# A change to a kernel

A Trainium2 kernel in Tile for eight cores. Each change is traced through the code before it is run; then its result is given, and at the end why.

## The inputs

From the reference program:

~~~python
D_MODEL = 2048
BATCH = 1
SEQ = 512
DEPTH = 1
CHUNK = 64
D_MIX = D_MODEL
SB_HEADS = 8
SB_HEAD_DIM = 128
SB_WIDTH = SB_HEADS * SB_HEAD_DIM
SB_BLOCK = 128
SG_GROUPS = 8
SG_WIDTH = D_MIX - SB_WIDTH
SG_GROUP_DIM = SG_WIDTH // SG_GROUPS
SG_BLOCK = 128
IN_WIDTH = 3 * SB_WIDTH + 2 * SG_WIDTH
PEER_HEADS = 8
PEER_N_KEYS = 128
PEER_N_EXPERTS = PEER_N_KEYS * PEER_N_KEYS
PEER_KEY_DIM = 128
PEER_TOPK = 16
PEER_TOKEN_BLOCK = 128
RMS_EPS = 1e-6
kernel_name = 'hybrid_stickbreak_gmlp_peer'
_drawn_inputs = setup_float32
def setup_float32(seed: int = 0) -> dict:
    key = jax.random.key(0)
    ks = jax.random.split(key, 16)
    f32 = jnp.float32
    nrm = lambda k, shape, scale: jax.random.normal(k, shape, f32) * scale
    gain = lambda k, shape: 1.0 + 0.02 * jax.random.normal(k, shape, f32)
    return {
        'x': jax.random.normal(ks[0], (BATCH, SEQ, D_MODEL), f32),
        'norm_mix': gain(ks[1], (DEPTH, D_MODEL)),
        'w_in': nrm(ks[2], (DEPTH, D_MODEL, IN_WIDTH), D_MODEL ** -0.5),
        'q_norm': gain(ks[3], (DEPTH, SB_HEAD_DIM)),
        'k_norm': gain(ks[4], (DEPTH, SB_HEAD_DIM)),
        'sg_norm': gain(ks[5], (DEPTH, SG_GROUPS, SG_GROUP_DIM)),
        'sg_w': nrm(ks[6], (DEPTH, SG_GROUPS, SG_BLOCK, SG_BLOCK), SG_BLOCK ** -0.5),
        'sg_b': 1.0 + 0.1 * jax.random.normal(ks[7], (DEPTH, SG_GROUPS, SG_BLOCK), f32),
        'out_norm_sb': gain(ks[8], (DEPTH, SB_WIDTH)),
        'out_norm_sg': gain(ks[9], (DEPTH, SG_WIDTH)),
        'w_out': nrm(ks[10], (DEPTH, D_MIX, D_MODEL), D_MIX ** -0.5),
        'norm_ffn': gain(ks[11], (DEPTH, D_MODEL)),
        'peer_w_query': nrm(ks[12], (DEPTH, D_MODEL, PEER_HEADS * 2 * PEER_KEY_DIM), D_MODEL ** -0.5),
        'peer_sub_keys': nrm(ks[13], (DEPTH, 2, PEER_N_KEYS, PEER_KEY_DIM), PEER_KEY_DIM ** -0.5),
        'peer_u': nrm(ks[14], (DEPTH, PEER_N_EXPERTS, D_MODEL), D_MODEL ** -0.5),
        'peer_v': nrm(ks[15], (DEPTH, PEER_N_EXPERTS, D_MODEL), PEER_HEADS ** -0.5),
    }
def setup_float32(seed=0):
    import zlib
    import numpy as np
    out = dict(_drawn_inputs(seed))
    spreads = {}
    factors = {'q_norm': 5.451,
     'k_norm': 5.368,
     'sg_norm': 4.2,
     'out_norm_sb': 3.449,
     'out_norm_sg': 3.451,
     'norm_ffn': 3.034}
    for name, (base, spread) in spreads.items():
        noise = np.random.default_rng([zlib.crc32(name.encode()), seed]).standard_normal(out[name].shape)
        drawn = base * np.exp(spread * noise) if base else spread * noise
        out[name] = __import__('jax').numpy.asarray(drawn.astype(out[name].dtype))
    for name, factor in factors.items():
        out[name] = (out[name] * factor).astype(out[name].dtype)
    return out
def setup_inputs():
    return {k: jnp.asarray(v).astype(jnp.bfloat16) for k, v in setup_float32(0).items()}
~~~

## The kernel

This version passes the check below. Parts that the changes do not touch are left out, as marked.

~~~python
from contextlib import ExitStack
import concourse.bass as bass
from concourse import mybir
from concourse.masks import make_identity
BF = mybir.dt.bfloat16
F32 = mybir.dt.float32
U32 = mybir.dt.uint32
AF = mybir.ActivationFunctionType
ALU = mybir.AluOpType
AX = mybir.AxisListType
GROUPS = [list(range(8))]
EPS = 1e-6
NEG = -3.0e38
KB = 1024
ET = mybir.EngineType
def input_shard_spec():
    s = ("core_a", "core_b", "hbm")
    return {
        "peer_w_query": (None, None, s),
        "peer_u": (None, s, None),
        "peer_v": (None, s, None),
        "sg_w": (None, s, None, None),
        "sg_b": (None, s, None),
        "sg_norm": (None, s, None),
        "out_norm_sb": (None, s),
        "out_norm_sg": (None, s),
    }
def kernel(tc, ins, outs):
    nc = tc.nc
    out = outs[0]
    with ExitStack() as es:
        const = es.enter_context(tc.sbuf_pool(name="const", bufs=1))
        uvp = es.enter_context(tc.sbuf_pool(name="uvp", bufs=1))
        ph = es.enter_context(tc.sbuf_pool(name="ph", bufs=1))
# ... lines 35 to 37 left out
        psu = es.enter_context(tc.psum_pool(name="psu", bufs=2))
        es.enter_context(tc.manual_schedule(engines={ET.PE, ET.DVE, ET.Activation}))
        def big(name):
            return psb.tile([128, 512], F32, name=name, tag="big")
        def tpb(name):
            return pst.tile([128, 1024], BF, name=name, tag="tp")
        def tpf(name):
            return pst.tile([128, 512], F32, name=name, tag="tp")
        def utp(name):
            return psu.tile([128, 1024], BF, name=name, tag="utp")
        def sm(shape, name, dt=F32):
            return small.tile(shape, dt, name=name, tag=name)
        pid = nc.sync.partition_id()
        xt = [ph.tile([128, 4, 512], BF, name=f"x{c}", offset=c * 4 * KB) for c in range(4)]
        prow = const.tile([16, 128], BF, name="prow")
        prowq = const.tile([2, 128], BF, name="prowq")
        prows = const.tile([3, 128], BF, name="prows")
# ... lines 55 to 57 left out
        for c in range(4):
            w_c = ph.tile([128, 4, 640], BF, name=f"win{c}", offset=40 * KB + c * 5 * KB)
            win.append(w_c)
        def load_w(c, s):
            src = wn[0, c * 512:(c + 1) * 512, bass.ds(pid * 128 + s * 1024, 128)]
            nc.sync.dma_start(out=win[c][:, :, s * 128:(s + 1) * 128], in_=src.rearrange("(k p) c -> p k c", p=128))
# ... lines 64 to 69 left out
        for s_ in (4, 3, 2):
            for c in range(4):
                load_w(c, s_)
        nc.sync.dma_start(out=prows[0:1, :], in_=ins["sg_norm"][0, :, :])
        nc.sync.dma_start(out=prows[1:2, :], in_=ins["out_norm_sb"][:, :])
        nc.sync.dma_start(out=prows[2:3, :], in_=ins["out_norm_sg"][:, :])
        nfrow = const.tile([1, 256], BF, name="nfrow")
        nc.sync.dma_start(out=nfrow[:].rearrange("o (a w) -> o a w", a=4),
                          in_=ins["norm_ffn"].rearrange("o (a w) -> o a w", a=4)[:, :, bass.ds(pid * 64, 64)])
        sgb = const.tile([1, 128], BF, name="sgb")
        nc.sync.dma_start(out=sgb[:], in_=ins["sg_b"][0, :, :])
        sgw = const.tile([128, 128], BF, name="sgw")
        nc.sync.dma_start(out=sgw[:], in_=ins["sg_w"][0, 0, :, :])
        skey = const.tile([128, 2, 128], BF, name="skey")
        nc.sync.dma_start(out=skey[:], in_=ins["peer_sub_keys"][0].rearrange("s n k -> n s k"))
        x_own = const.tile([128, 4, 256], BF, name="x_own")
# ... lines 86 to 88 left out
        zsel = const.tile([128, 15], F32, name="zsel")
        warm = const.tile([128, 512], BF, name="warm")
# ... lines 91 to 93 left out
        omask = const.tile([128, 8], F32, name="omask")
        nc.sync.dma_start(out=omask[:], in_=zsel[:, bass.ds(7 - pid, 8)])
        ident = const.tile([128, 128], BF, name="ident")
        make_identity(nc, ident[:])
        identf = const.tile([128, 128], F32, name="identf")
        make_identity(nc, identf[:])
        ones = const.tile([128, 128], BF, name="ones")
        nc.gpsimd.memset(ones[:], 1.0)
        onesf = const.tile([128, 128], F32, name="onesf")
        nc.gpsimd.memset(onesf[:], 1.0)
        negones = const.tile([128, 128], BF, name="negones")
        nc.gpsimd.memset(negones[:], -1.0)
        negtri = const.tile([128, 128], BF, name="negtri")
        nc.gpsimd.affine_select(out=negtri[:], in_=negones[:], pattern=[[-1, 128]], compare_op=ALU.is_ge,
                                fill=0.0, base=0, channel_multiplier=1)
        zeros = const.tile([128, 128], BF, name="zeros")
        nc.gpsimd.memset(zeros[:], 0.0)
        maskneg = const.tile([128, 128], BF, name="maskneg")
        nc.gpsimd.affine_select(out=maskneg[:], in_=zeros[:], pattern=[[1, 128]], compare_op=ALU.is_gt,
                                fill=-30000.0, base=0, channel_multiplier=-1)
        eps = const.tile([128, 1], F32, name="eps")
        nc.gpsimd.memset(eps[:], EPS)
        eps2 = const.tile([128, 1], F32, name="eps2")
        nc.gpsimd.memset(eps2[:], EPS * EPS)
        iota = const.tile([128, 128, 16], BF, name="iota")
        nc.gpsimd.iota(iota[:], pattern=[[1, 128], [0, 16]], base=0, channel_multiplier=0,
                       allow_small_or_imprecise_dtypes=True)
        iota16 = const.tile([128, 16, 64], BF, name="iota16")
        nc.gpsimd.iota(iota16[:], pattern=[[1, 16], [0, 64]], base=0, channel_multiplier=0,
                       allow_small_or_imprecise_dtypes=True)
        nc.scalar.preload_act_table_set("natural_log_exp_and_others")
        def rstd_act(dst, src, scale, bias=eps):
            nc.scalar.activation(dst, src, AF.Ln, scale=scale, bias=bias[:, 0:1])
            nc.scalar.activation(dst, dst, AF.Exp, scale=-0.5)
        def hilo(pay, src, o=512, n=4):
            nc.vector.tensor_copy(pay[:, o:o + n], src)
            nc.vector.tensor_tensor(out=pay[:, o + n:o + 2 * n], in0=src, in1=pay[:, o:o + n], op=ALU.subtract)
        def sumhilo(dst, allv, o=512, n=4):
            v = allv[:, :, o:o + 2 * n].rearrange("p r (h t) -> p t h r", h=2)
            nc.vector.tensor_reduce(out=dst, in_=v, axis=AX.XY, op=ALU.add)
        wP = tpf("wP")
        for _ in range(7):
# ... lines 136 to 138 left out
        gmix = const.tile([128, 16], F32, name="gmix")
# ... lines 140 to 142 left out
        junk = ph.tile([128, 512], BF, name="junk", offset=20 * KB)
        junk2 = ph.tile([128, 512], BF, name="junk2", offset=22 * KB)
        hT = ph.tile([128, 16, 512], BF, name="hT", offset=24 * KB)
        qP = big("qP")
        kP = big("kP")
        def xtr(c):
# ... lines 149 to 155 left out
            for e in range(2):
# ... lines 157 to 161 left out
                for k in range(2):
# ... lines 163 to 166 left out
                    else:
                        nc.scalar.activation(hT[:, kt, :], tp[:, k * 512:(k + 1) * 512], AF.Copy,
                                             scale=gmix[:, kt:kt + 1])
        def xmm(c, s_, p):
            for k in range(4):
                kt = c * 4 + k
                nc.tensor.matmul(p[:], win[c][:, k, s_ * 128:(s_ + 1) * 128], hT[:, kt, :], start=kt == 0, stop=kt == 15)
# ... lines 174 to 180 left out
        dge = ph.tile([128, 4, 128], BF, name="dge", offset=12 * KB)
# ... lines 182 to 186 left out
        def bcast_diag(col, n, pool, name):
            dgs = []
            for t in range(n):
                dg = pool(f"{name}dg{t}")
                nc.vector.tensor_scalar(out=dg[:], in0=identf[:], scalar1=col[:, t:t + 1], scalar2=None, op0=ALU.mult)
                dgs.append(dg)
            return dgs
        def bcast_rows(dst, dgs, name):
            p = tpf(name + "P")
            for t, dg in enumerate(dgs):
                nc.tensor.matmul(p[:, t * 128:(t + 1) * 128], onesf[:], dg[:], start=True, stop=True)
            nc.vector.tensor_copy(dst, p[:, 0:len(dgs) * 128])
        def uvt(name, slot):
            return uvp.tile([128, 2048], BF, name=name, offset=slot * 4 * KB)
        US = (0, 1, 2, 3, 4, 3, 4, 0, 1, 18, 19, 3, 4, 5, 6, 2)
        UT = (7, 8, 9, 10, 11, 12, 13, 14, 15, 16, 7, 8, 9, 10, 11, 12)
        VT = (17, 0, 1, 18, 13, 19, 3, 14, 4, 5, 6, 2, 15, 16, 7, 8)
        us = [None] * 16
        ut = [None] * 16
        wo = [None, None]
        wq = [None, None]
        def load_u(g, eng=nc.sync):
            us[g] = uvt(f"us{g}", US[g])
            src = ins["peer_u"][0, g * 128:(g + 1) * 128, :].rearrange("(m j) (a f) -> a j m f", m=4, a=4)
            dst = us[g][:].rearrange("p (m f) -> p m f", m=4)
            for a in range(4):
                eng.dma_start(out=dst[a * 32:(a + 1) * 32, :, :], in_=src[a])
        def utrans(*gs):
            for g in gs:
                ut[g] = uvt(f"ut{g}", UT[g])
                nc.vector.transpose(ut[g][:].bitcast(U32).rearrange("p (b m j) -> p b m j", b=8, m=4),
                                    us[g][:].bitcast(U32).rearrange("p (m b u) -> p b m u", m=4, b=8))
        def utv(g, i):
            return ut[g][:].rearrange("p (b e par) -> p b par e", b=8, par=2)[:, i // 2, i % 2, :]
# ... lines 221 to 230 left out
        wqs = ins["peer_w_query"][0].rearrange("(a h r u q) c -> h a u r (q c)", a=4, h=2, r=4, u=32)
        def load_wq(h):
            wq[h] = uvt(f"wq{h}", (2, 17)[h])[:].rearrange("p (r c) -> p r c", r=4)
            for a in range(4):
                nc.sync.dma_start(out=wq[h][a * 32:(a + 1) * 32, :, :], in_=wqs[h, a])
        def keep_warm(n):
            for _ in range(n):
                wk_ = utp("wk")
                nc.tensor.matmul(wk_[:].bitcast(F32), warm[:, 0:128], warm[:], start=True, stop=True)
        def wcol(kt, s, n=1):
            return win[kt // 4][:, kt % 4, s * 128:(s + n) * 128]
        with tc.sbuf_pool(name="att", bufs=1) as att:
            def projT(s_, name, kts_=range(16), p=None):
                p = p or big(name)
                for kt in kts_:
                    nc.tensor.matmul(p[:], wcol(kt, s_), hT[:, kt, :], start=kt == 0, stop=kt == 15)
                return p
            def projt(s_, name, ts=(0, 1, 2, 3), p=None):
                p = p or big(name)
                for t in ts:
                    for kt in range(16):
                        nc.tensor.matmul(p[:, t * 128:(t + 1) * 128], hT[:, kt, t * 128:(t + 1) * 128], wcol(kt, s_),
                                         start=kt == 0, stop=kt == 15)
                return p
            qsq = att.tile([128, 512], BF, name="qsq")
            ksq = att.tile([128, 512], BF, name="ksq")
# ... lines 257 to 260 left out
            gqk = const.tile([128, 2], F32, name="gqk")
# ... lines 262 to 264 left out
            kms = psu.tile([128, 512], F32, name="kms", tag="utp")
# ... lines 266 to 268 left out
            dgs = bcast_diag(rsr, 4, lambda nm: att.tile([128, 128], F32, name=nm, tag="dgx", bufs=4), "rbx")
            gP = projt(4, "gP", (0,))
            def qk2(qP_, ms, gain, name):
                rs = att.tile([128, 512], F32, name="qkrs", bufs=2)
                rstd_act(rs[:], ms[:], 1.0 / 128, eps2)
                dst = att.tile([128, 512], F32, name=name + "n")
                nc.vector.scalar_tensor_tensor(out=dst[:], in0=qP_[:], scalar=gain, in1=rs[:],
                                               op0=ALU.mult, op1=ALU.mult)
                return dst
            qn = qk2(qP, qms, gqk[:, 0:1], "q")
            kn = qk2(kP, kms, gqk[:, 1:2], "k")
            rbx = ph.tile([128, 512], F32, name="rbx", offset=17 * KB)
# ... lines 281 to 283 left out
            z2 = psu.tile([128, 512], F32, name="z2", tag="utp")
            zv = [z0[:, 0:512], z13[:, 0:384], z2[:, 0:256], z13[:, 384:512]]
            grp = [(z13, 512), (z0, 512), (z2, 256)]
            for j in (3, 1, 0, 2):
                nc.tensor.matmul(zv[j], kn[:, j * 128:(j + 1) * 128], qn[:, j * 128:512], start=j != 1, stop=True,
                                 skip_group_check=j == 1)
                nc.tensor.matmul(zv[j][:, 0:128], ident[:], maskneg[:], start=False, stop=True, skip_group_check=True)
            projt(4, "gP", (1, 2, 3), gP)
            uP = projT(3, "uP")
# ... lines 293 to 295 left out
            def nabs(i):
                z_, n = grp[i]
                ab[i] = ph.tile([128, n], F32, name=f"ab{i}", offset=i * 2 * KB)
                nc.scalar.activation(ab[i][:], z_[:, 0:n], AF.Abs)
                nc.scalar.activation(ab[i][:], ab[i][:], AF.Exp, scale=-1.0)
                nc.scalar.activation(ab[i][:], ab[i][:], AF.Ln, bias=1.0)
            def softp(i):
                z_, n = grp[i]
                f = ph.tile([128, n], F32, name=f"sp{i}", offset=6 * KB + i * 2 * KB)
                nc.vector.scalar_tensor_tensor(out=f[:], in0=z_[:, 0:n], scalar=0.0, in1=ab[i][:],
                                               op0=ALU.max, op1=ALU.add)
                sph[i] = att.tile([128, n], BF, name=f"sph{i}")
                spl[i] = att.tile([128, n], BF, name=f"spl{i}")
                nc.vector.tensor_copy(sph[i][:], f[:])
                nc.vector.tensor_tensor(out=spl[i][:], in0=f[:], in1=sph[i][:], op=ALU.subtract)
# ... lines 311 to 314 left out
            us_ = ph.tile([128, 512], F32, name="us_", offset=20 * KB)
            nc.vector.tensor_tensor(out=us_[:], in0=uP[:], in1=rbx[:], op=ALU.mult)
            uT = att.tile([128, 512], BF, name="uT")
            vg = att.tile([128, 512], F32, name="vg")
            for t in range(4):
                nc.scalar.activation(vg[:, t * 128:(t + 1) * 128], gP[:, t * 128:(t + 1) * 128], AF.Gelu,
                                     scale=rsr[:, t:t + 1])
            nc.scalar.activation(uT[:], us_[:], AF.Gelu)
            nc.scalar.preload_act_table_set("natural_log_exp_and_others")
            ssv = sm([128, 4], "ssv")
            vsq = ph.tile([128, 512], F32, name="vsq", offset=22 * KB)
# ... lines 326 to 329 left out
            vb = att.tile([128, 4, 128], BF, name="vb")
            nc.vector.tensor_tensor(out=vb[:], in0=vg[:].rearrange("p (t c) -> p t c", t=4),
                                    in1=rsv[:].unsqueeze(2).to_broadcast([128, 4, 128]), op=ALU.mult)
            vP = [None, None]
            def v_mm(t):
                h = t // 2
                if t % 2 == 0:
                    vP[h] = big(f"vP{h}")
                for kt in range(16):
                    nc.tensor.matmul(vP[h][:, (t % 2) * 128:(t % 2 + 1) * 128], hT[:, kt, t * 128:(t + 1) * 128], wcol(kt, 2),
                                     start=kt == 0, stop=kt == 15)
            v_mm(0)
            gp2 = tpb("gp2")
            nc.tensor.transpose(gp2[:, 0:3], prows[0:3, :], ident[0:3, 0:3])
            nc.tensor.transpose(gp2[:, 128:256], sgw[:], ident[:])
            nc.tensor.transpose(gp2[:, 256:384], skey[:, 0, :], ident[:])
            nc.tensor.transpose(gp2[:, 384:512], skey[:, 1, :], ident[:])
            bBp = psu.tile([128, 512], F32, name="bBp", tag="utp")
            nc.tensor.matmul(bBp[:, 0:128], ones[0:1, :], sgb[0:1, :], start=True, stop=True)
            nc.tensor.matmul(bBp[:, 128:384], ones[0:1, :], nfrow[0:1, :], start=True, stop=True)
            gains = const.tile([128, 3], F32, name="gains")
            nc.vector.tensor_copy(gains[:], gp2[:, 0:3])
            sgwT = const.tile([128, 128], BF, name="sgwT")
            nc.vector.tensor_copy(sgwT[:], gp2[:, 128:256])
            nc.vector.memset(sgwT[64:128, 0:64], 0.0)
            skT = const.tile([128, 2, 128], BF, name="skT")
            bB = const.tile([128, 384], F32, name="bB")
            def pay_y(src, gain, name, n=512):
                pay = att.tile([128, n + n // 64], BF, name=name + "pay")
                sq = att.tile([128, n], BF, name=name + "ysq")
                nc.scalar.activation(sq[:], src, AF.Square)
                nc.vector.tensor_scalar(out=pay[:, 0:n], in0=src, scalar1=gain, scalar2=None, op0=ALU.mult)
                return pay, sq
            def ss_mm(sq, name, n=512):
                sp = tpf(name + "ss")
                for t in range(n // 128):
                    nc.tensor.matmul(sp[:, t:t + 1], sq[:, t * 128:(t + 1) * 128], ones[:, 0:1], start=True, stop=True)
                return sp[:, 0:n // 128]
            hv = [[sph[1][:, 0:512], spl[1][:, 0:512]], [sph[0][:, 0:384], spl[0][:, 0:384]],
                  [sph[2][:, 0:256], spl[2][:, 0:256]], [sph[0][:, 384:512], spl[0][:, 384:512]]]
            wj = [None] * 4
            def mass(j):
                n = 512 - 128 * j
                z_ = zv[j]
                for jj in range(3, j, -1):
                    for p in range(2):
                        nc.tensor.matmul(z_[:, 128 * (jj - j):n], negones[:], hv[jj][p], start=False, stop=False,
                                         skip_group_check=True)
                for p in range(2):
                    nc.tensor.matmul(z_[:, 0:n], negtri[:], hv[j][p], start=False, stop=p == 1, skip_group_check=True)
            def weight(j):
                n = 512 - 128 * j
                wj[j] = att.tile([128, n], BF, name=f"w{j}")
                nc.scalar.activation(wj[j][:], zv[j][:, 0:n], AF.Exp)
            vv = att.tile([128, 512], BF, name="vv")
            def vv_t(t):
                nc.scalar.activation(vv[:, t * 128:(t + 1) * 128], vP[t // 2][:, (t % 2) * 128:(t % 2 + 1) * 128], AF.Copy,
                                     scale=rsr[:, t:t + 1])
            nc.scalar.copy(bB[:], bBp[:, 0:384])
            mass(3)
            mass(2)
            v_mm(1)
            mass(1)
            mass(0)
            for j in (3, 2, 1, 0):
                weight(j)
            nc.scalar.copy(skT[:].rearrange("p s n -> p (s n)"), gp2[:, 256:512])
            vv_t(0)
            vv_t(1)
            v_mm(2)
            mP = psu.tile([128, 512], F32, name="mP", tag="utp")
            for t in range(4):
                nc.tensor.matmul(mP[:, t * 128:(t + 1) * 128], vb[:, t, :], sgwT[:], start=True, stop=True)
            ysg = att.tile([128, 512], F32, name="ysg")
            nc.vector.scalar_tensor_tensor(out=ysg[:].rearrange("p (t c) -> p t c", t=4),
                                           in0=mP[:].rearrange("p (t c) -> p t c", t=4), scalar=gains[:, 0:1],
                                           in1=bB[:, 0:128].unsqueeze(1).to_broadcast([128, 4, 128]),
                                           op0=ALU.mult, op1=ALU.add)
            nc.vector.tensor_tensor(out=ysg[:], in0=ysg[:], in1=uT[:], op=ALU.mult)
            pay_sg, sq_sg = pay_y(ysg[:], gains[:, 2:3], "sg")
            v_mm(3)
            vv_t(2)
            vv_t(3)
            hilo(pay_sg, ss_mm(sq_sg, "sg"))
            utrans(0)
            yP = [big(f"yP{h}") for h in range(2)]
            for h in range(2):
                nj = 2 * h + 2
                for j in range(nj):
                    c0 = max(h * 256, j * 128)
                    nc.tensor.matmul(yP[h][:, c0 - h * 256:256], vv[:, j * 128:(j + 1) * 128],
                                     wj[j][:, c0 - j * 128:h * 256 + 256 - j * 128], start=j == 0, stop=j == nj - 1)
            sb = [pay_y(yP[h][:, 0:256], gains[:, 1:2], f"sb{h}", 256) for h in range(2)]
            keep_warm(1)
            for h in range(2):
                hilo(sb[h][0], ss_mm(sb[h][1], f"sb{h}", 256), 256, 2)
            ysg_all = ph.tile([128, 8, 520], BF, name="sgall", offset=60 * KB)
            ysb_all = [ph.tile([128, 8, 260], BF, name=f"sball{h}", offset=69 * KB + h * 4160) for h in range(2)]
            with tc.collective(replica_groups=GROUPS, shared_outs=[y_[:] for y_ in (ysg_all, *ysb_all)], sems=3) as cc:
                ag = [(ysg_all, pay_sg), (ysb_all[0], sb[0][0]), (ysb_all[1], sb[1][0])]
                inc = [cc.remote_dma_broadcast_einops(d[:], p_[:], remote_sem=sem, repeat="R p f -> S p R f")
                       for (d, p_), sem in zip(ag, cc.sems)]
                for (d, _), sem, i in zip(ag, cc.sems, inc):
                    cc.wait_inc(sem, i, acquire=[d[:]])
            utrans(1, 2)
            load_wq(0)
            load_wq(1)
            keep_warm(1)
            def ystat(rs, allv, n):
                sumhilo(rs, allv, n, n // 128)
                rstd_act(rs, rs, 1.0 / 1024)
            rs_sg = sm([128, 4], "rssg")
            rs_sb = sm([128, 4], "rssb")
            x1t = ph.tile([128, 4, 256], F32, name="x1t", offset=24 * KB)
            x1 = const.tile([128, 4, 256], BF, name="x1")
# ... lines 445 to 450 left out
            def sg_mm(t):
                xP[t] = big(f"xP{t}")
                for r in range(8):
                    nc.tensor.matmul(xP[t][:, 0:256], ysg_all[:, r, t * 128:(t + 1) * 128], wo[1][:, r, :],
                                     start=r == 0, stop=r == 7)
            def sg_el(t):
                nc.vector.scalar_tensor_tensor(out=x1t[:, t, :], in0=xP[t][:, 0:256], scalar=rs_sg[:, t:t + 1],
                                               in1=x_own[:, t, :], op0=ALU.mult, op1=ALU.add)
            def x1_mm(t):
                for r in range(8):
                    nc.tensor.matmul(xP[t][:, 256:512], ysb_all[t // 2][:, r, t % 2 * 128:(t % 2 + 1) * 128], wo[0][:, r, :],
                                     start=r == 0, stop=r == 7)
            def x1_el(t):
                x1f[t] = ph.tile([128, 256], F32, name=f"x1f{t}", offset=28 * KB + t * KB)
                nc.vector.scalar_tensor_tensor(out=x1f[t][:], in0=xP[t][:, 256:512], scalar=rs_sb[:, t:t + 1],
                                               in1=x1t[:, t, :], op0=ALU.mult, op1=ALU.add)
                xg = ph.tile([128, 256], BF, name=f"xg{t}", offset=32 * KB + t * 512)
                nc.vector.tensor_tensor(out=xg[:], in0=x1f[t][:], in1=bB[:, 128:384], op=ALU.mult)
                xgs[t] = xg
                jk = ph.tile([128, 256], BF, name=f"jk{t}", offset=34 * KB + t * 512)
                nc.scalar.activation(jk[:], x1f[t][:], AF.Square, accum_out=ss2[:, t:t + 1])
            def x1_tr(t):
                h2p[t] = utp(f"h2p{t}")
                for j in range(2):
                    nc.tensor.transpose(h2p[t][:, j * 128:(j + 1) * 128],
                                        xgs[t][:].rearrange("p (c j) -> p j c", j=2)[:, j, :], ident[:])
            def x1_pay(t):
                pay = ph.tile([128, 258], BF, name=f"h2pay{t}", offset=36 * KB + t * KB)
                hilo(pay, ss2[:, t:t + 1], 256, 1)
                nc.vector.tensor_copy(pay[:, 0:256], h2p[t][:, 0:256])
                h2pay[t] = pay
            ystat(rs_sg[:], ysg_all, 512)
            sg_mm(0)
            sg_el(0)
            sg_mm(1)
            sg_el(1)
            ystat(rs_sb[:, 0:2], ysb_all[0], 256)
            x1_mm(0)
            x1_el(0)
            x1_mm(1)
# ... lines 491 to 493 left out
            sg_mm(2)
            sg_el(2)
            x1_tr(1)
            x1_pay(1)
            sg_mm(3)
            sg_el(3)
            ystat(rs_sb[:, 2:4], ysb_all[1], 256)
            x1_mm(2)
            x1_el(2)
            x1_mm(3)
            x1_el(3)
            x1_tr(2)
            x1_pay(2)
            x1_tr(3)
# ... lines 508 to 510 left out
            h2 = [ph.tile([128, 8, 258], BF, name=f"h2{t}", offset=t * 4128) for t in range(4)]
            with tc.collective(replica_groups=GROUPS, shared_outs=[h[:] for h in h2], sems=4) as cc:
                inc = [cc.remote_dma_broadcast_einops(h2[t][:], h2pay[t][:], remote_sem=cc.sems[t],
                                                      repeat="R p f -> S p R f") for t in range(4)]
                for t in range(4):
                    cc.wait_inc(cc.sems[t], inc[t], acquire=[h2[t][:]])
            utrans(3)
            for g in range(5, 15):
# ... lines 519 to 521 left out
        h2s = ph.tile([128, 16, 512], BF, name="h2s", offset=60 * KB)
        with tc.sbuf_pool(name="gb", bufs=1) as gb:
            qa = [big("qa0"), big("qa1")]
            rs2 = sm([128, 4], "rs2")
            def h2stat(t):
                sumhilo(rs2[:, t:t + 1], h2[t], 256, 1)
                rstd_act(rs2[:, t:t + 1], rs2[:, t:t + 1], 1.0 / 2048)
            def qmm(t, m):
                for i, (r, j) in enumerate(kts):
                    nc.tensor.matmul(qa[m][:, t * 128:(t + 1) * 128], wq[r // 4][:, r % 4, j * 256 + m * 128:j * 256 + (m + 1) * 128],
                                     h2[t][:, r, j * 128:(j + 1) * 128], start=i == 0, stop=i == 15)
            rb = [None] * 4
            def rb_dg(t):
                dg = gb.tile([128, 128], BF, name=f"rbdg{t}")
                nc.vector.tensor_scalar(out=dg[:], in0=ident[:], scalar1=rs2[:, t:t + 1], scalar2=None, op0=ALU.mult)
                rb[t] = dg
            def rb_mm(t):
                p = tpf(f"rb{t}P")
                nc.tensor.matmul(p[:, 0:128], ones[:], rb[t][:], start=True, stop=True)
                rb[t] = gb.tile([128, 128], BF, name=f"rb{t}")
                nc.vector.tensor_copy(rb[t][:], p[:, 0:128])
            def h2scale(t, eng, r0, r1):
                eng.tensor_tensor(out=h2s[:, 2 * r0:2 * r1, t * 128:(t + 1) * 128].rearrange("p (r j) t -> p r j t", j=2),
                                  in0=h2[t][:, r0:r1, 0:256].rearrange("p r (j t) -> p r j t", j=2),
                                  in1=rb[t][:].unsqueeze(1).unsqueeze(1).to_broadcast([128, r1 - r0, 2, 128]), op=ALU.mult)
            qhi = [ph.tile([128, 512], BF, name=f"qhi{m}", offset=56 * KB + m * KB) for m in range(2)]
            qlo = [ph.tile([128, 512], BF, name=f"qlo{m}", offset=58 * KB + m * KB) for m in range(2)]
            qsq = [ph.tile([128, 512], BF, name=f"qsq{m}", offset=21 * KB + m * KB) for m in range(2)]
            def qsplit(m):
                nc.scalar.copy(qhi[m][:], qa[m][:])
                nc.vector.tensor_tensor(out=qlo[m][:], in0=qa[m][:], in1=qhi[m][:], op=ALU.subtract)
            def rb_scale(t):
                rb_mm(t)
                h2scale(t, nc.gpsimd, 6, 8)
                h2scale(t, nc.vector, 0, 6)
# ... lines 557 to 569 left out
            act = ph.tile([128, 16, 512], BF, name="act", offset=24 * KB)
            def ustage(g, hooks=(), fin=True):
                ap_ = big(f"a{g}")
                for i in range(16):
                    for at, fn in hooks:
                        if at == i:
                            fn()
                    nc.tensor.matmul(ap_[:], utv(g, i), h2s[:, i, :], start=i == 0, stop=i == 15)
                if not fin:
                    return ap_
                nc.scalar.activation(act[:, g, :], ap_[:], AF.Gelu)
            sP = [big("s1P"), big("s2P")]
            def score(m):
                for t in range(4):
                    for i, q_ in enumerate((qhi[m], qlo[m])):
                        nc.tensor.matmul(sP[m][:, t * 128:(t + 1) * 128], q_[:, t * 128:(t + 1) * 128], skT[:, m, :],
                                         start=i == 0, stop=i == 1)
            ssqP = tpf("ssqP")
            ssq = sm([128, 4], "ssq")
            def score1():
                score(1)
                for t in range(4):
                    for m in range(2):
                        nc.tensor.matmul(ssqP[:, t:t + 1], qsq[m][:, t * 128:(t + 1) * 128], ones[:, 0:1],
                                         start=m == 0, stop=m == 1)
                nc.scalar.copy(ssq[:], ssqP[:, 0:4])
# ... lines 596 to 602 left out
            tv = gb.tile([128, 2, 4, 16], F32, name="tv")
            ti = gb.tile([128, 2, 4, 16], U32, name="ti")
            for m in range(2):
# ... lines 606 to 608 left out
                for t in range(4):
                    s_in = sP[m][:, t * 128:(t + 1) * 128]
                    wk = gb.tile([128, 128], F32, name="wk", bufs=2)
# ... lines 612 to 616 left out
            tib = gb.tile([128, 2, 64], BF, name="tib")
            nc.vector.tensor_copy(tib[:], ti[:].rearrange("p m t k -> p m (t k)"))
            cand = ph.tile([128, 4, 16, 16], F32, name="cand", offset=16896)
            nc.vector.tensor_tensor(out=cand[:], in0=tv[:, 0, :, :].unsqueeze(3).to_broadcast([128, 4, 16, 16]),
                                    in1=tv[:, 1, :, :].unsqueeze(2).to_broadcast([128, 4, 16, 16]), op=ALU.add)
            cv = gb.tile([128, 4, 16], F32, name="cv")
            ci = gb.tile([128, 4, 16], U32, name="ci")
            for t in range(4):
                c_in = cand[:, t, :, :].rearrange("p a b -> p (a b)")
                wk2 = gb.tile([128, 256], F32, name="wk2", bufs=2)
# ... lines 627 to 633 left out
            trip = gb.tile([128, 3, 64], BF, name="trip")
            gd = gb.tile([128, 4, 16], F32, name="gd")
# ... lines 636 to 645 left out
            ab2 = gb.tile([128, 2, 64], U32, name="ab2")
# ... lines 647 to 649 left out
            abb = gb.tile([128, 2, 64], BF, name="abb")
            nc.vector.tensor_copy(abb[:], ab2[:])
            for m in range(2):
                eq = gb.tile([128, 16, 64], BF, name="eq")
# ... lines 654 to 656 left out
                pr_ = ph.tile([128, 4, 16, 16], BF, name=f"pr{m}", offset=56 * KB + m * 2 * KB)
# ... lines 658 to 664 left out
            src = gb.tile([16, 8, 3, 64], BF, name="src")
            def trs():
                for q0, qn_ in ((0, 2), (2, 1)):
                    tr = tpb(f"tr{q0}") if q0 == 0 else utp(f"tr{q0}")
                    for q in range(q0, q0 + qn_):
                        for t in range(4):
                            o = (q - q0) * 512 + t * 128
                            nc.tensor.transpose(tr[0:16, o:o + 128], trip[:, q, t * 16:(t + 1) * 16], ident[:])
                    for q in range(q0, q0 + qn_):
                        nc.vector.tensor_copy(src[:, :, q, :],
                                              tr[0:16, (q - q0) * 512:(q - q0 + 1) * 512].rearrange("p (s t) -> p s t", s=8))
# ... lines 676 to 678 left out
            rec = gb.tile([128, 3, 64], BF, name="rec")
            with tc.collective(replica_groups=GROUPS, shared_outs=[rec[:]], sems=1) as cc:
                inc = cc.remote_dma_broadcast_einops(rec[:].rearrange("p q t -> p (q t)"),
                                                     src[:].rearrange("p s q t -> p s (q t)"),
                                                     remote_sem=cc.sems[0], rearrange="R k S t -> S (R k) t")
                cc.wait_inc(cc.sems[0], inc, acquire=[rec[:]])
            gs = ph.tile([128, 128, 64], BF, name="gs", offset=40 * KB)
            for c in range(4):
                oh2 = gb.tile([128, 128, 16], BF, name="oh2", bufs=2)
                oh1 = gb.tile([128, 128, 16], BF, name="oh1", bufs=2)
# ... lines 689 to 695 left out
                def gchunk(b, c=c, oh1=oh1, oh2=oh2):
                    gp4 = psu.tile([128, 512], F32, name=f"gp{c}{b}", tag="utp")
                    for i in range(4):
                        t = b * 4 + i
                        nc.tensor.matmul(gp4[:, i * 128:(i + 1) * 128], oh2[:, :, t], oh1[:, :, t], start=True, stop=True)
                    t0 = c * 16 + b * 4
                    dst = gs[:, :, t0:t0 + 4].rearrange("p i t -> p t i")
                    srcv = gp4[:].rearrange("p (t i) -> p t i", t=4)
                    nc.scalar.copy(dst, srcv)
                utrans(*((12,), (13,), (14, 15), ())[c])
                ustage(9 + c, [(4 * b, lambda b=b: gchunk(b)) for b in range(4)])
            grec = ph.tile([128, 8, 16, 64], BF, name="grec", offset=0)
            with tc.collective(replica_groups=GROUPS, shared_outs=[grec[:]], sems=1) as cc:
                inc = cc.remote_dma_broadcast_einops(
                    grec[:].rearrange("p r g t -> p r (g t)"),
                    gs[:].rearrange("p (s g) t -> p s (g t)", s=8),
                    remote_sem=cc.sems[0], rearrange="R p S f -> S p R f")
                cc.wait_inc(cc.sems[0], inc, acquire=[grec[:]])
            for g in range(13, 16):
                ustage(g)
# ... lines 716 to 724 left out
            def comm(a2a=(), gather=()):
                todo = [(rcv, part, dict(rearrange="R p S f -> S p R f")) for part, *_, rcv in a2a]
                todo = [(o, oc, dict(repeat="R p f -> S p R f")) for _, oc, o in gather] + todo
                with tc.collective(replica_groups=GROUPS, shared_outs=[d[:] for d, _, _ in todo], sems=len(todo)) as cc:
                    inc = [cc.remote_dma_broadcast_einops(d[:], s_[:], remote_sem=sem, **kw)
                           for (d, s_, kw), sem in zip(todo, cc.sems)]
                    for (d, _, _), sem, i in zip(todo, cc.sems, inc):
                        cc.wait_inc(sem, i, acquire=[d[:]])
                for (part, t, c0, c1, base, rcv), oc, orow in gather:
                    nc.sync.dma_start(out=out[0, t * 128:(t + 1) * 128, c0:c1], in_=orow[:].rearrange("p s f -> p (s f)"))
            def reduce(pc):
                part, t, c0, c1, base, rcv = pc
                w = (c1 - c0) // 8
                oc = ph.tile([128, w], BF, name=f"oc{t}{c0}", offset=56 * KB + t * 512 + c0 // 4)
                with nc.allow_low_precision("summed in fp32, rounded once"):
                    nc.vector.tensor_reduce(out=oc[:], in_=rcv[:].rearrange("p r f -> p f r"), axis=AX.X, op=ALU.add)
                return pc, oc, ph.tile([128, 8, w], BF, name=f"orow{t}{c0}", offset=40 * KB + base)
            def piece(t, c0, c1, hook=None):
                w = (c1 - c0) // 8
                base = (t % 2) * 4 * KB + c0 * 2
                part = ph.tile([128, 8, w], BF, name=f"part{t}{c0}", offset=base)
                row = part[:].rearrange("p s f -> p (s f)")
                for a in range(c0, c1, 512):
# ... lines 748 to 753 left out
                    xr = gb.tile([128, 8, 64], BF, name="xr", bufs=2)
# ... lines 755 to 761 left out
                rcv = ph.tile([128, 8, w], BF, name=f"rcv{t}{c0}", offset=8 * KB + base)
# ... lines 763 to 777 left out
~~~

## The check

Each version is built for the chip and then run in the instruction-level simulator with its race detector on. The run must end, and the outputs must be finite and agree with the reference within bounds. A version can fail by a data race, a semaphore race, a deadlock, NaN or inf, wrong values, a read of memory that it has not written, or a refusal by the build. The simulator fills memory that was never written with NaN and refuses most reads of bytes that still belong to an earlier tile. Tile gives a tile its slot at its first write; tiles of one tag take their slots in the order in which the code first writes them, while other ready work may be reordered; a deadlock over slots is found when the kernel is built.

## Change 1, to the kernel above

~~~diff
--- before.py
+++ after.py
@@ -67,7 +67,7 @@
             load_w(c, 1)
         nc.sync.dma_start(out=prowq[0:1, :], in_=ins["q_norm"][:, :])
         nc.sync.dma_start(out=prowq[1:2, :], in_=ins["k_norm"][:, :])
-        for s_ in (4, 3, 2):
+        for s_ in (4, 2, 3):
             for c in range(4):
                 load_w(c, s_)
         nc.sync.dma_start(out=prows[0:1, :], in_=ins["sg_norm"][0, :, :])
@@ -289,7 +289,6 @@
                                  skip_group_check=j == 1)
                 nc.tensor.matmul(zv[j][:, 0:128], ident[:], maskneg[:], start=False, stop=True, skip_group_check=True)
             projt(4, "gP", (1, 2, 3), gP)
-            uP = projT(3, "uP")
             sph = [None] * 3
             spl = [None] * 3
             ab = [None] * 3
@@ -312,14 +311,10 @@
                 nabs(i)
             for i in range(3):
                 softp(i)
-            us_ = ph.tile([128, 512], F32, name="us_", offset=20 * KB)
-            nc.vector.tensor_tensor(out=us_[:], in0=uP[:], in1=rbx[:], op=ALU.mult)
-            uT = att.tile([128, 512], BF, name="uT")
             vg = att.tile([128, 512], F32, name="vg")
             for t in range(4):
                 nc.scalar.activation(vg[:, t * 128:(t + 1) * 128], gP[:, t * 128:(t + 1) * 128], AF.Gelu,
                                      scale=rsr[:, t:t + 1])
-            nc.scalar.activation(uT[:], us_[:], AF.Gelu)
             nc.scalar.preload_act_table_set("natural_log_exp_and_others")
             ssv = sm([128, 4], "ssv")
             vsq = ph.tile([128, 512], F32, name="vsq", offset=22 * KB)
@@ -339,6 +334,7 @@
                     nc.tensor.matmul(vP[h][:, (t % 2) * 128:(t % 2 + 1) * 128], hT[:, kt, t * 128:(t + 1) * 128], wcol(kt, 2),
                                      start=kt == 0, stop=kt == 15)
             v_mm(0)
+            v_mm(1)
             gp2 = tpb("gp2")
             nc.tensor.transpose(gp2[:, 0:3], prows[0:3, :], ident[0:3, 0:3])
             nc.tensor.transpose(gp2[:, 128:256], sgw[:], ident[:])
@@ -354,13 +350,16 @@
             nc.vector.memset(sgwT[64:128, 0:64], 0.0)
             skT = const.tile([128, 2, 128], BF, name="skT")
             bB = const.tile([128, 384], F32, name="bB")
-            def pay_y(src, gain, name, n=512):
-                pay = att.tile([128, n + n // 64], BF, name=name + "pay")
-                sq = att.tile([128, n], BF, name=name + "ysq")
-                nc.scalar.activation(sq[:], src, AF.Square)
-                nc.vector.tensor_scalar(out=pay[:, 0:n], in0=src, scalar1=gain, scalar2=None, op0=ALU.mult)
+            def pay_y(src, gain, name, dve=False):
+                pay = att.tile([128, 260], BF, name=name + "pay")
+                sq = att.tile([128, 256], BF, name=name + "ysq")
+                if dve:
+                    nc.vector.tensor_tensor(out=sq[:], in0=src, in1=src, op=ALU.mult)
+                else:
+                    nc.scalar.activation(sq[:], src, AF.Square)
+                nc.vector.tensor_scalar(out=pay[:, 0:256], in0=src, scalar1=gain, scalar2=None, op0=ALU.mult)
                 return pay, sq
-            def ss_mm(sq, name, n=512):
+            def ss_mm(sq, name, n=256):
                 sp = tpf(name + "ss")
                 for t in range(n // 128):
                     nc.tensor.matmul(sp[:, t:t + 1], sq[:, t * 128:(t + 1) * 128], ones[:, 0:1], start=True, stop=True)
@@ -386,32 +385,15 @@
                 nc.scalar.activation(vv[:, t * 128:(t + 1) * 128], vP[t // 2][:, (t % 2) * 128:(t % 2 + 1) * 128], AF.Copy,
                                      scale=rsr[:, t:t + 1])
             nc.scalar.copy(bB[:], bBp[:, 0:384])
-            mass(3)
-            mass(2)
-            v_mm(1)
-            mass(1)
-            mass(0)
             for j in (3, 2, 1, 0):
+                mass(j)
                 weight(j)
-            nc.scalar.copy(skT[:].rearrange("p s n -> p (s n)"), gp2[:, 256:512])
-            vv_t(0)
-            vv_t(1)
+                if j == 2:
+                    nc.scalar.copy(skT[:].rearrange("p s n -> p (s n)"), gp2[:, 256:512])
             v_mm(2)
-            mP = psu.tile([128, 512], F32, name="mP", tag="utp")
+            v_mm(3)
             for t in range(4):
-                nc.tensor.matmul(mP[:, t * 128:(t + 1) * 128], vb[:, t, :], sgwT[:], start=True, stop=True)
-            ysg = att.tile([128, 512], F32, name="ysg")
-            nc.vector.scalar_tensor_tensor(out=ysg[:].rearrange("p (t c) -> p t c", t=4),
-                                           in0=mP[:].rearrange("p (t c) -> p t c", t=4), scalar=gains[:, 0:1],
-                                           in1=bB[:, 0:128].unsqueeze(1).to_broadcast([128, 4, 128]),
-                                           op0=ALU.mult, op1=ALU.add)
-            nc.vector.tensor_tensor(out=ysg[:], in0=ysg[:], in1=uT[:], op=ALU.mult)
-            pay_sg, sq_sg = pay_y(ysg[:], gains[:, 2:3], "sg")
-            v_mm(3)
-            vv_t(2)
-            vv_t(3)
-            hilo(pay_sg, ss_mm(sq_sg, "sg"))
-            utrans(0)
+                vv_t(t)
             yP = [big(f"yP{h}") for h in range(2)]
             for h in range(2):
                 nj = 2 * h + 2
@@ -419,24 +401,49 @@
                     c0 = max(h * 256, j * 128)
                     nc.tensor.matmul(yP[h][:, c0 - h * 256:256], vv[:, j * 128:(j + 1) * 128],
                                      wj[j][:, c0 - j * 128:h * 256 + 256 - j * 128], start=j == 0, stop=j == nj - 1)
-            sb = [pay_y(yP[h][:, 0:256], gains[:, 1:2], f"sb{h}", 256) for h in range(2)]
-            keep_warm(1)
-            for h in range(2):
-                hilo(sb[h][0], ss_mm(sb[h][1], f"sb{h}", 256), 256, 2)
-            ysg_all = ph.tile([128, 8, 520], BF, name="sgall", offset=60 * KB)
-            ysb_all = [ph.tile([128, 8, 260], BF, name=f"sball{h}", offset=69 * KB + h * 4160) for h in range(2)]
-            with tc.collective(replica_groups=GROUPS, shared_outs=[y_[:] for y_ in (ysg_all, *ysb_all)], sems=3) as cc:
-                ag = [(ysg_all, pay_sg), (ysb_all[0], sb[0][0]), (ysb_all[1], sb[1][0])]
-                inc = [cc.remote_dma_broadcast_einops(d[:], p_[:], remote_sem=sem, repeat="R p f -> S p R f")
-                       for (d, p_), sem in zip(ag, cc.sems)]
-                for (d, _), sem, i in zip(ag, cc.sems, inc):
-                    cc.wait_inc(sem, i, acquire=[d[:]])
-            utrans(1, 2)
-            load_wq(0)
-            load_wq(1)
-            keep_warm(1)
-            def ystat(rs, allv, n):
-                sumhilo(rs, allv, n, n // 128)
+            sb = [pay_y(yP[h][:, 0:256], gains[:, 1:2], f"sb{h}") for h in range(2)]
+            nc.scalar.preload_act_table_set("gelu_and_others")
+            mP = psu.tile([128, 512], F32, name="mP", tag="utp")
+            for t in range(4):
+                nc.tensor.matmul(mP[:, t * 128:(t + 1) * 128], vb[:, t, :], sgwT[:], start=True, stop=True)
+            mix = ph.tile([128, 512], F32, name="mix", offset=20 * KB)
+            uP = [None, None]
+            us_ = [ph.tile([128, 256], F32, name=f"us{h}", offset=12 * KB + h * KB) for h in range(2)]
+            uT = [att.tile([128, 256], BF, name=f"uT{h}") for h in range(2)]
+            ysg = [ph.tile([128, 256], F32, name=f"ysg{h}", offset=14 * KB + h * KB) for h in range(2)]
+            sg = [None, None]
+            def u_mm(h, k0, k1):
+                if k0 == 0:
+                    uP[h] = big(f"uP{h}")
+                for kt in range(k0, k1):
+                    nc.tensor.matmul(uP[h][:, 0:256], wcol(kt, 3), hT[:, kt, h * 256:(h + 1) * 256], start=kt == 0, stop=kt == 15)
+            def u_el(h):
+                hs = slice(h * 256, (h + 1) * 256)
+                nc.vector.tensor_tensor(out=us_[h][:], in0=uP[h][:, 0:256], in1=rbx[:, hs], op=ALU.mult)
+                nc.scalar.activation(uT[h][:], us_[h][:], AF.Gelu)
+                nc.vector.tensor_tensor(out=ysg[h][:], in0=mix[:, hs], in1=uT[h][:], op=ALU.mult)
+                sg[h] = pay_y(ysg[h][:], gains[:, 2:3], f"sg{h}", dve=True)
+            def pay_ss(pays, h, name):
+                hilo(pays[h][0], ss_mm(pays[h][1], f"{name}{h}"), 256, 2)
+            u_mm(0, 0, 8)
+            pay_ss(sb, 0, "sb")
+            u_mm(0, 8, 12)
+            pay_ss(sb, 1, "sb")
+            u_mm(0, 12, 16)
+            nc.vector.scalar_tensor_tensor(out=mix[:].rearrange("p (t c) -> p t c", t=4),
+                                           in0=mP[:].rearrange("p (t c) -> p t c", t=4), scalar=gains[:, 0:1],
+                                           in1=bB[:, 0:128].unsqueeze(1).to_broadcast([128, 4, 128]),
+                                           op0=ALU.mult, op1=ALU.add)
+            u_el(0)
+            u_mm(1, 0, 16)
+            pay_ss(sg, 0, "sg")
+            utrans(0)
+            u_el(1)
+            nc.scalar.preload_act_table_set("natural_log_exp_and_others")
+            ysb_all = [ph.tile([128, 8, 260], BF, name=f"sball{h}", offset=60 * KB + h * 4160) for h in range(2)]
+            ysg_all = [ph.tile([128, 8, 260], BF, name=f"sgall{h}", offset=69 * KB + h * 4160) for h in range(2)]
+            def ystat(rs, allv):
+                sumhilo(rs, allv, 256, 2)
                 rstd_act(rs, rs, 1.0 / 1024)
             rs_sg = sm([128, 4], "rssg")
             rs_sb = sm([128, 4], "rssb")
@@ -448,21 +455,21 @@
             x1f = [None] * 4
             h2p = [None] * 4
             h2pay = [None] * 4
-            def sg_mm(t):
+            def sb_mm(t):
                 xP[t] = big(f"xP{t}")
                 for r in range(8):
-                    nc.tensor.matmul(xP[t][:, 0:256], ysg_all[:, r, t * 128:(t + 1) * 128], wo[1][:, r, :],
+                    nc.tensor.matmul(xP[t][:, 0:256], ysb_all[t // 2][:, r, t % 2 * 128:(t % 2 + 1) * 128], wo[0][:, r, :],
                                      start=r == 0, stop=r == 7)
-            def sg_el(t):
-                nc.vector.scalar_tensor_tensor(out=x1t[:, t, :], in0=xP[t][:, 0:256], scalar=rs_sg[:, t:t + 1],
+            def sb_el(t):
+                nc.vector.scalar_tensor_tensor(out=x1t[:, t, :], in0=xP[t][:, 0:256], scalar=rs_sb[:, t:t + 1],
                                                in1=x_own[:, t, :], op0=ALU.mult, op1=ALU.add)
             def x1_mm(t):
                 for r in range(8):
-                    nc.tensor.matmul(xP[t][:, 256:512], ysb_all[t // 2][:, r, t % 2 * 128:(t % 2 + 1) * 128], wo[0][:, r, :],
+                    nc.tensor.matmul(xP[t][:, 256:512], ysg_all[t // 2][:, r, t % 2 * 128:(t % 2 + 1) * 128], wo[1][:, r, :],
                                      start=r == 0, stop=r == 7)
             def x1_el(t):
                 x1f[t] = ph.tile([128, 256], F32, name=f"x1f{t}", offset=28 * KB + t * KB)
-                nc.vector.scalar_tensor_tensor(out=x1f[t][:], in0=xP[t][:, 256:512], scalar=rs_sb[:, t:t + 1],
+                nc.vector.scalar_tensor_tensor(out=x1f[t][:], in0=xP[t][:, 256:512], scalar=rs_sg[:, t:t + 1],
                                                in1=x1t[:, t, :], op0=ALU.mult, op1=ALU.add)
                 xg = ph.tile([128, 256], BF, name=f"xg{t}", offset=32 * KB + t * 512)
                 nc.vector.tensor_tensor(out=xg[:], in0=x1f[t][:], in1=bB[:, 128:384], op=ALU.mult)
@@ -479,31 +486,42 @@
                 hilo(pay, ss2[:, t:t + 1], 256, 1)
                 nc.vector.tensor_copy(pay[:, 0:256], h2p[t][:, 0:256])
                 h2pay[t] = pay
-            ystat(rs_sg[:], ysg_all, 512)
-            sg_mm(0)
-            sg_el(0)
-            sg_mm(1)
-            sg_el(1)
-            ystat(rs_sb[:, 0:2], ysb_all[0], 256)
+            with tc.collective(replica_groups=GROUPS, shared_outs=[y_[:] for y_ in (*ysb_all, *ysg_all)], sems=4) as cc:
+                ag = [(ysb_all[0], sb[0][0]), (ysb_all[1], sb[1][0]), (ysg_all[0], sg[0][0]), (ysg_all[1], sg[1][0])]
+                inc = []
+                for i, ((d, p_), sem) in enumerate(zip(ag, cc.sems)):
+                    if i == 3:
+                        cc.wait_inc(cc.sems[0], inc[0], acquire=[ysb_all[0][:]])
+                        sb_mm(0)
+                        pay_ss(sg, 1, "sg")
+                    inc.append(cc.remote_dma_broadcast_einops(d[:], p_[:], remote_sem=sem, repeat="R p f -> S p R f"))
+                for i in range(1, 4):
+                    cc.wait_inc(cc.sems[i], inc[i], acquire=[ag[i][0][:]])
+            utrans(1)
+            ystat(rs_sb[:, 0:2], ysb_all[0])
+            ystat(rs_sb[:, 2:4], ysb_all[1])
+            load_wq(0)
+            load_wq(1)
+            sb_el(0)
+            for t in range(1, 4):
+                sb_mm(t)
+                sb_el(t)
+            ystat(rs_sg[:, 0:2], ysg_all[0])
             x1_mm(0)
             x1_el(0)
             x1_mm(1)
             x1_el(1)
             x1_tr(0)
             x1_pay(0)
-            sg_mm(2)
-            sg_el(2)
+            ystat(rs_sg[:, 2:4], ysg_all[1])
+            x1_mm(2)
+            x1_el(2)
             x1_tr(1)
             x1_pay(1)
-            sg_mm(3)
-            sg_el(3)
-            ystat(rs_sb[:, 2:4], ysb_all[1], 256)
-            x1_mm(2)
-            x1_el(2)
             x1_mm(3)
-            x1_el(3)
             x1_tr(2)
             x1_pay(2)
+            x1_el(3)
             x1_tr(3)
             x1_pay(3)
             for t in range(4):
@@ -514,7 +532,7 @@
                                                       repeat="R p f -> S p R f") for t in range(4)]
                 for t in range(4):
                     cc.wait_inc(cc.sems[t], inc[t], acquire=[h2[t][:]])
-            utrans(3)
+            utrans(2, 3)
             for g in range(5, 15):
                 load_u(g)
             keep_warm(1)
~~~

### Trace

1. Hunks in order.
 - Weight loads: section order 4,2,3 replaces 4,3,2 in `win[c]`.
 - `uP`, `us_`, `uT` and their Gelu leave the early part.
 - `v_mm(1)` moves up behind `v_mm(0)`.
 - `pay_y` and `ss_mm` become 256 wide, with a `dve` option.
 - `mass(j)`/`weight(j)` interleave, and the skT copy sits after `weight(2)`.
 - u, mix and ysg become halves: `mix` at 20 KB, `us_` at 12–14 KB, `ysg` at 14–16 KB, `uP0/uP1` of tag "big".
 - The first collective gets four sems and four 260-wide outputs, with compute before its fourth send.
 - `sg_mm` becomes `sb_mm`; all four `xP` are opened before x1.
 - `utrans(1,2)`…`utrans(3)` becomes `utrans(1)`…`utrans(2,3)`. Two `keep_warm(1)` go.

2. Load order. `load_w(c, s)` fills columns `s*128:(s+1)*128` of `win[c]`, and s still covers 4, 2, 3. Each reader goes through `wcol(kt, s)`, so a later section 3 only delays `u_mm`.

3. Score banks. `z13` holds zv[3] (columns 384:512) and zv[1] (0:384). Can `mass(1)` damage zv[3], or collide with its read? `mass` uses `start=False` throughout, so no bits are cleared and only columns 0:384 change. Tile orders PE's writes to that bank against Act's `weight(3)`. `mass(0)` works in z0 and `mass(2)` in z2. `weight(j)` needs only zv[j], finished by its own `stop=p == 1` matmul just ahead. Every `hv` part was produced earlier by `softp`.

4. v banks. `v_mm(0)` and `v_mm(1)` write vP0 columns 0:128 and 128:256. The second group's `start` clears the bank's bits but not data, and the first group has already ended, as the Trainium skill's PSUM page allows. `v_mm(2)` and `v_mm(3)` do the same in vP1. `vv_t(0..3)` come after all four.

5. Slots of "big". The pool sizes are in lines left out (35–37). Eight banks less psu's two leave at most six; four for "big" fits the tiles qP, kP, gP and the z tiles. Taking four: vP0 takes a slot freed by qP or kP. vP1 waits at most for gP, whose readers, the four vg Gelus, precede in Act order. yP0/yP1 take the z slots after the weights. uP0/uP1 take vP0/vP1's, whose `vv_t` precede. xP0 and xP1 follow yP's two readers in `pay_y`; xP2 and xP3 follow `u_el(0)` and `u_el(1)`. Four xP then stay live until `x1_el(t)`, and nothing else asks for "big" before qa0. No cycle at four; fewer would stall `sb_mm(3)`, and the count is unseen.

6. Tags "utp" and "tp". mP needs z2 or bBp freed: `weight(2)` and `nc.scalar.copy(bB...)` come earlier on Act. mP ends at the `mix` operation, before h2p0. gp2's last reader is the skT copy, ahead of all `ss_mm`; each `sp` is consumed by its own `hilo`.

7. Bytes in `ph`. us_0 12–13 KB, us_1 13–14 KB, ysg 14–16 KB (256×4 = 1 KB each). `sp2` ends at 11 KB and rbx starts at 17 KB, so neither is touched. x3 and dge lie under them, used in the early phase as far as printed. mix 20–22 KB lies over junk and below vsq at 22. hT (24–40 KB) is read until `u_mm(1)`; x1t at 24 KB is first written in `sb_el(0)`, later in program order. ysb_all: 61440 + 8320 = 69760; ysg_all begins at 70656 and ends at 78976. No overlap.

8. Values of the halves. `u_mm(0)` runs kt 0–7, 8–11, 12–15, with start at 0 and stop at 15; the `ss_mm` between goes to another bank. `u_el(h)` uses rbx and mix columns `hs`. Mix is mP·gain + bias, then multiplied by uT, the same product as before. `hilo(..., 256, 2)` fills 256:258 and 258:260 of a 260-wide payload; `sumhilo` reads 256:260 into two columns. rs_sb 0:2 and 2:4 are written before `sb_el`; rs_sg 0:2 before `x1_el(0)`, 2:4 before `x1_el(2)`. wo[0] stays with sb, wo[1] with sg.

9. Collective. Sends 0, 1, 2; wait on sem 0; `sb_mm(0)`; `pay_ss(sg, 1, "sg")`; send 3; waits 1–3. Can cores wait in a circle? Sem 0 needs only every core's send 0, and sb0's payload is complete before any collective wait. Send 3 needs sg1's sums, behind `sb_mm(0)` on PE, which needs sem 0 alone. Each output has its own sem, so no increment fills another's wait. `sb_mm(0)` reads ysb_all[0] after its `acquire`; xP and the x1 names are set above. Whether the builder admits compute inside this context is not printed; the order itself is sound.

10. Removed `utrans(2)`. `load_wq(0)` uses slot 2, and `US[2]` is 2: us2 is still unread, because `utrans(2, 3)` now comes after the h2 collective. Is us2 overwritten, or is there a cycle? wq0 takes its slot at its first write, so its DMA waits for us2's release, which includes the later transpose. On DVE the transpose stands behind the x1 chain, and that chain reads ysb_all, ysg_all, wo, x_own and bB, never wq. us2 has no need of wq either, and ut2's slot 9 is otherwise unclaimed in the printed tables. If Sync blocks on this DMA, the first collective is earlier and DVE still reaches `utrans(2)`; neither `x1_pay` nor `utrans(2)` awaits the h2 exchange. `qmm` reads wq afterwards. The load is late, not wrong.

11. x1 tail. `x1_tr(2)` precedes `x1_el(3)` and reads xgs[2], set in `x1_el(2)`. h2p2 takes h2p0's slot, released by `x1_pay(0)`; h2p3 takes h2p1's. `x1_mm` into columns 256:512 clears bits only; columns 0:256 keep their data, and `sb_el` has been issued before.

12. Engine rules. `sq = src*src` takes two SBUF inputs at partition 0, legal on DVE. The gelu preload precedes both uT Gelus and natural_log returns before `ystat`.

13. Weighing. No certain fault is found. The riskiest access is wq0 over us2, closed by slot assignment at first write with no dependency of `utrans(2, 3)` on wq. Remaining doubt lies in the unseen "big" count and compute inside the collective. The forecast is a pass.

Verdict before the run: it passes the check (chance of passing: 80 in 100).

### Result

The version passed the check.

## Why change 1 passed

A near version read memory that it had not written, or went out of bounds:

~~~text
concourse.bass_interp.WorkerFailure: Worker process crashed during simulation: 2 (exit code 1), 4 (exit code 1)
Worker 2 raised RuntimeError: Attempt to read data for sbuf tensor sball0_785 (id: 106) accessed memory that's uninitialized
(The other workers' errors are in this exception's `raised`, and on stderr.)
~~~

From that version to this one:

~~~diff
--- before.py
+++ after.py
@@ -492,9 +492,10 @@
                 for i, ((d, p_), sem) in enumerate(zip(ag, cc.sems)):
                     if i == 3:
+                        cc.wait_inc(cc.sems[0], inc[0], acquire=[ysb_all[0][:]])
                         sb_mm(0)
                         pay_ss(sg, 1, "sg")
                     inc.append(cc.remote_dma_broadcast_einops(d[:], p_[:], remote_sem=sem, repeat="R p f -> S p R f"))
-                for (d, _), sem, i in zip(ag, cc.sems, inc):
-                    cc.wait_inc(sem, i, acquire=[d[:]])
+                for i in range(1, 4):
+                    cc.wait_inc(cc.sems[i], inc[i], acquire=[ag[i][0][:]])
             utrans(1)
             ystat(rs_sb[:, 0:2], ysb_all[0])
~~~

The change now reads `ysb_all[0]` while the collective is still open: `sb_mm(0)` and `pay_ss(sg, 1, "sg")` stand ahead of the fourth send. The place that could most easily break is that read of bytes the peers write.

The rule comes from the tools' settled behaviour. `cc.wait_inc`, as called here, runs nothing and holds no engine; it makes this core's later accesses to the `acquire` buffers wait for the announced count. So its place in the code matters. Here `cc.wait_inc(cc.sems[0], inc[0], acquire=[ysb_all[0][:]])` precedes `sb_mm(0)`, and PE's read of the tile waits for the count on `cc.sems[0]`.

The near version made all four declarations after the loop, behind `sb_mm(0)`. That read therefore depended on no arrival, and Worker 2's message names `sball0_785` as uninitialized, which is `ysb_all[0]`. The error names no instruction, but in the near version `sb_mm(0)` is the only read of `ysb_all[0]` that stands before its declaration; `ystat` and `sb_mm(1)` follow it in both versions, and moving that one declaration is all that the repair does.

No circle arises: send 3 depends, through `pay_ss` behind `sb_mm(0)` on PE, on every core's send 0, and send 0 depends on none of the four sends. The declarations for the other three buffers precede their first readers, `ystat` and `sb_mm(2)` onward.

On a chip. No chip run of this version is shown, and a pass in the simulator leaves that open.

The trace in hindsight. Step 9 decided it: "`sb_mm(0)` reads ysb_all[0] after its `acquire`". It also doubted compute inside the context, which the pass settles for this build.

Three steps contain false words. Step 1: "u, mix and ysg become halves"; `mix` is one tile of 512 columns, written by one operation, and only its reads in `u_el(h)` are halves. Step 2: "Each reader goes through `wcol(kt, s)`"; `xmm` indexes `win[c][:, k, ...]` directly. Step 10: "ut2's slot 9 is otherwise unclaimed in the printed tables"; `UT[12]` is 9 as well, though its transpose comes much later. None of these changes the outcome.

Step 5 rested on the left-out pool sizes and guessed four "big" slots; the pass shows that the real count suffices. It also settles, in the simulator, the late release of us2's slot 2 to wq0 in step 10, which step 13 ranked as riskiest above the `ysb_all[0]` read.

To carry over. When compute that reads a received buffer is moved inside a collective, check that the `cc.wait_inc` acquiring that buffer stands before the first read in the code, and that the count it awaits does not depend on a send which itself waits for that compute.
